# A change to a kernel

A Trainium2 kernel in Tile. Each change is traced through the code before it is run; then its result is given, and at the end why.

## The inputs

From the reference program:

~~~python
D_MODEL = 1024
BATCH = 1
SEQ = 1024
DEPTH = 1
DEC_BATCH = 1
DEC_SEQ = 32
PAST_LEN = 512
CHUNK = 64
N_META = 16
Q_BLOCK = 128
SB_HEADS = 8
SB_HEAD_DIM = 64
SB_WIDTH = SB_HEADS * SB_HEAD_DIM
HG_HEADS = 4
HG_HEAD_DIM = 128
HG_WIDTH = HG_HEADS * HG_HEAD_DIM
D_FF = 2816
EPS = 1e-6
IN_SPLITS = [SB_WIDTH, SB_WIDTH, SB_WIDTH, HG_WIDTH, HG_WIDTH, HG_WIDTH, HG_WIDTH, D_MODEL, D_MODEL]
N_IN = sum(IN_SPLITS)
kernel_name = 'streaming_stickbreak_hgrn2_macaron'
_drawn_inputs = setup_inputs
def setup_inputs(seed: int = 0) -> dict:
    key = jax.random.key(seed)
    ks = jax.random.split(key, 32)
    nrm = lambda k, s, sc: jax.random.normal(k, s, jnp.float32) * sc
    gain = lambda k, s: 1.0 + 0.02 * jax.random.normal(k, s, jnp.float32)
    L_cache = N_META + PAST_LEN
    return {
        'x_prompt': nrm(ks[0], (BATCH, SEQ, D_MODEL), 1.0),
        'x_sample': nrm(ks[1], (DEC_BATCH, DEC_SEQ, D_MODEL), 1.0),
        'cache_sb_k': nrm(ks[2], (DEPTH, DEC_BATCH, L_cache, SB_HEADS, SB_HEAD_DIM), 1.0),
        'cache_sb_v': nrm(ks[3], (DEPTH, DEC_BATCH, L_cache, SB_HEADS, SB_HEAD_DIM), 1.0),
        'state_hgrn': nrm(ks[4], (DEPTH, DEC_BATCH, HG_HEADS, HG_HEAD_DIM, HG_HEAD_DIM), 0.5),
        'meta_tokens': nrm(ks[5], (N_META, D_MODEL), 1.0),
        'ffn1_norm': gain(ks[6], (DEPTH, D_MODEL)),
        'ffn1_w_gate': nrm(ks[7], (DEPTH, D_MODEL, D_FF), D_MODEL ** -0.5),
        'ffn1_w_up': nrm(ks[8], (DEPTH, D_MODEL, D_FF), D_MODEL ** -0.5),
        'ffn1_w_down': nrm(ks[9], (DEPTH, D_FF, D_MODEL), D_FF ** -0.5),
        'mix_norm': gain(ks[10], (DEPTH, D_MODEL)),
        'w_in': nrm(ks[11], (DEPTH, D_MODEL, N_IN), D_MODEL ** -0.5),
        'b_gate': nrm(ks[12], (DEPTH, 2 * D_MODEL), 0.02),
        'hg_lb_logits': nrm(ks[13], (DEPTH + 1, HG_WIDTH), 0.1),
        'hg_out_norm': gain(ks[14], (DEPTH, HG_WIDTH)),
        'w_branch_a': nrm(ks[15], (DEPTH, SB_WIDTH, D_MODEL), SB_WIDTH ** -0.5),
        'w_branch_b': nrm(ks[16], (DEPTH, HG_WIDTH, D_MODEL), HG_WIDTH ** -0.5),
        'w_out': nrm(ks[17], (DEPTH, D_MODEL, D_MODEL), D_MODEL ** -0.5),
        'ffn2_norm': gain(ks[18], (DEPTH, D_MODEL)),
        'ffn2_w_gate': nrm(ks[19], (DEPTH, D_MODEL, D_FF), D_MODEL ** -0.5),
        'ffn2_w_up': nrm(ks[20], (DEPTH, D_MODEL, D_FF), D_MODEL ** -0.5),
        'ffn2_w_down': nrm(ks[21], (DEPTH, D_FF, D_MODEL), D_FF ** -0.5),
        'final_norm': gain(ks[22], (D_MODEL,)),
    }
def setup_inputs(seed=0):
    import zlib
    import numpy as np
    out = dict(_drawn_inputs(seed))
    spreads = {}
    factors = {'ffn1_norm': 5.47,
     'b_gate': 22.554,
     'hg_out_norm': 64.0,
     'ffn2_norm': 8.0,
     'final_norm': 7.965,
     'cache_sb_k': 8.0,
     'cache_sb_v': 6.738}
    for name, (base, spread) in spreads.items():
        noise = np.random.default_rng([zlib.crc32(name.encode()), seed]).standard_normal(out[name].shape)
        drawn = base * np.exp(spread * noise) if base else spread * noise
        out[name] = __import__('jax').numpy.asarray(drawn.astype(out[name].dtype))
    for name, factor in factors.items():
        out[name] = (out[name] * factor).astype(out[name].dtype)
    return out
~~~

## The kernel

This version passes the check below. Parts that the changes do not touch are left out, as marked.

~~~python
from contextlib import ExitStack
import numpy as np
import concourse.bass as bass
import concourse.tile as tile
from concourse import mybir
from concourse._compat import with_exitstack
F32 = mybir.dt.float32
F32R = mybir.dt.float32r
BF16 = mybir.dt.bfloat16
AF = mybir.ActivationFunctionType
ALU = mybir.AluOpType
AX = mybir.AxisListType
P = 128
D = 1024
KC = D // P
N_META = 16
SEQ = 1024
NS = 32
T = N_META + SEQ + NS
SAMP0 = N_META + SEQ
TT = ((0, 400), (400, 384), (784, 288))
TD = ((16, 384), (400, 384), (784, 288))
TW = 400
D_FF = 2816
FC = D_FF // P
SB_HEADS = 8
HD = 64
HG = 4
L_CACHE = 528
EPS = 1e-6
NEG = -1.0e30
COL_QA, COL_KA, COL_VA, COL_ZF, COL_IH, COL_QH, COL_G, COL_GA, COL_GB = (
    0, 512, 1024, 1536, 2048, 2560, 3072, 3584, 4608)
BL = 32
GW = 384
LEVELS = (64, 32, 16, 8, 4, 2, 1)
NF = len(LEVELS) - 1
FLOOR = 2.0 ** -63
def _constants():
    ident = np.eye(P, dtype=np.float32)
    ones = np.ones((P, P), np.float32)
    i = np.arange(P)
    causal = np.where(i[None, :] < i[:, None], 0.0, NEG).astype(np.float32)
    sample = np.tile(causal[:NS, :NS], (4, 1))
    s = np.arange(BL)
    masks = []
    for L in LEVELS[2:]:
        same = (s[:, None] // (2 * L)) == (s[None, :] // (2 * L))
        left = (s[:, None] // L) % 2 == 0
        right = (s[None, :] // L) % 2 == 1
        masks.append((same & left & right).astype(np.float32))
    masks.append(np.eye(BL, dtype=np.float32))
    masks = np.tile(np.stack(masks, 1).reshape(BL, NF * BL), (4, 1))
    reset = np.ones((P, GW), np.float32)
    reset[:, ::P] = 0.0
    return np.ascontiguousarray(
        np.concatenate([ident, ones, causal, sample, masks, reset], 1))
C_ID, C_ON, C_CA, C_SM, C_HG, C_RS, C_END = (
    0, 128, 256, 384, 416, 416 + NF * BL, 416 + NF * BL + GW)
BANKS = {"mm": 2, "z": 4, "tr": 1, "o": 1}
def rev(ap):
    last = ap.ap[-1]
    return bass.AP(ap.tensor, ap.offset + (last[1] - 1) * last[0],
                   [list(x) for x in ap.ap[:-1]] + [[-last[0], last[1]]])
@with_exitstack
def tile_encoder_step(ctx, tc, x_prompt, x_sample, cache_k, cache_v, state_hgrn, meta_tokens,
# ... lines 67 to 71 left out
    V, A, G, PE = nc.vector, nc.scalar, nc.gpsimd, nc.tensor
    table = {"set": None, "used": []}
    order = mybir.DependencyInfo(mybir.DependencyClass.NoSync, mybir.DependencyReason.DATA)
    def functions(name):
        load = A.preload_act_table_set(name).ins
        for i in table["used"]:
            tc.add_manual_dep(load, i.name, order, reason="table")
        table["set"], table["used"], table["name"] = load, [], name
    def act(out, in_, func, **more):
        i = A.activation(out, in_, func, **more).ins
        tc.add_manual_dep(i, table["set"].name, order, reason="table")
        table["used"].append(i)
    base = ctx.enter_context(tc.tile_pool(name="base", bufs=1))
    wp = ctx.enter_context(tc.tile_pool(name="wp", bufs=3))
    psum = ctx.enter_context(tc.tile_pool(name="psum", bufs=2, space=bass.MemoryType.PSUM))
    dram = ctx.enter_context(tc.tile_pool(name="dram", bufs=1, space=bass.MemoryType.DRAM))
    rot = [0]
    def bank(tag=None, rotate=False):
        if rotate:
            tag = ("mm", "z", "mm", "z", "tr", "z", "o", "z")[rot[0] % 8]
            rot[0] += 1
        return psum.tile([P, 512], F32, tag=tag, name=f"ps_{tag}", bufs=BANKS[tag])
    cst = base.tile([P, C_CA], F32, name="cst")
    nc.sync.dma_start(cst, const[:, :C_CA])
    cst2 = base.tile([P, C_END - C_CA], F32, name="cst2")
# ... lines 97 to 102 left out
    gains = base.tile([P, 3, KC], F32, name="gains")
    nc.gpsimd.dma_start(gains[:, 0, :], ffn1_norm[0].rearrange("(k p) -> p k", p=P))
    identb = base.tile([P, P], BF16, name="identb")
    causalb = base.tile([P, P], BF16, name="causalb")
    epsb = base.tile([P, 1], F32, name="epsb")
    V.memset(epsb, EPS)
    oneb = base.tile([P, 1], F32, name="oneb")
    V.memset(oneb, 1.0)
    functions("natural_log_exp_and_others")
    class Wide:
        def __init__(self, tag, dt):
            self.tiles = [base.tile([P, KC, n], dt, tag=f"{tag}{j}", name=f"{tag}{j}")
                          for j, (_, n) in enumerate(TT)]
        def __getitem__(self, key):
            p, k, s = key
            for tile_, (t0, n) in zip(self.tiles, TT):
                if t0 <= s.start and s.stop <= t0 + n:
                    return tile_[p, k, s.start - t0:s.stop - t0]
            raise IndexError(s)
    big = Wide
    def weights(parts, own=None):
        raw = wp.tile([P, D], F32, tag="raw", name="raw", bufs=2)
        n = 0
        for src, k in parts:
            m = src.shape[-1]
            dst = raw[:, n:n + k * m]
            if k > 1:
                nc.sync.dma_start(dst.rearrange("p (k m) -> p k m", k=k),
                                  src.rearrange("(k p) m -> p k m", p=P))
            else:
                nc.sync.dma_start(dst, src)
            n += k * m
        if own is None:
            hi = wp.tile([P, D], F32R, tag="whi", name="whi")
            lo = wp.tile([P, D], F32R, tag="wlo", name="wlo")
        else:
            hi, lo = own()
        A.activation(hi, raw, AF.Copy)
        V.tensor_tensor(lo, raw, hi.bitcast(F32), op=ALU.subtract)
        return hi, lo
    mark = [None]
    def products(ps, n, terms):
        last = len(terms) - 1
        for j, (wh, wl, xh, xl) in enumerate(terms):
            PE.matmul(ps[:, :n], wh, xh, start=(j == 0), stop=False)
            PE.matmul(ps[:, :n], wh, xl, start=False, stop=False)
            mark[0] = PE.matmul(ps[:, :n], wl, xh, start=False, stop=(j == last)).ins
    def ktile(w, k):
        return w[:, k * P:(k + 1) * P]
    def split(dst_h, dst_l, src):
        A.activation(dst_h, src, AF.Copy)
        V.tensor_tensor(dst_l, src, dst_h.bitcast(F32), op=ALU.subtract)
    width = [TW]
    def normalise(pool, srcs, xh, xl, j, R, t0, n):
        s = slice(t0, t0 + n)
        for k in range(KC):
            g = gains[:, j, k:k + 1]
            A.activation(xh[:, k, s], srcs[k], AF.Copy, scale=g)
            V.scalar_tensor_tensor(xl[:, k, s], srcs[k], g, xh[:, k, s].bitcast(F32),
                                   op0=ALU.mult, op1=ALU.subtract)
        tots = []
        for first, last, eng in ((0, 5, G), (5, KC, V)):
            tot = pool.tile([P, width[0]], F32, tag="tot", name="tot", bufs=2)
            A.activation(tot[:, :n], srcs[first], AF.Square)
            for k in range(first + 1, last):
                sq = pool.tile([P, width[0]], F32, tag="sq", name="sq", bufs=2)
                A.activation(sq[:, :n], srcs[k], AF.Square)
                eng.tensor_tensor(tot[:, :n], tot[:, :n], sq[:, :n], op=ALU.add)
            tots.append(tot)
        def finish():
            ps = bank(rotate=True)
            PE.matmul(ps[:, :n], ones, tots[0][:, :n], start=True, stop=False)
            PE.matmul(ps[:, :n], ones, tots[1][:, :n], start=False, stop=True)
            scale_rows(pool, ps, R, t0, n)
        waiting.append(finish)
    waiting = []
    def finish_one():
        while waiting:
            waiting.pop(0)()
    def scale_rows(pool, ps, R, t0, n):
        s = slice(t0, t0 + n)
        ms = pool.tile([P, width[0]], F32, tag="ms", name="ms", bufs=1)[:, :n]
        y = pool.tile([P, width[0]], F32, tag="ys", name="ys", bufs=1)[:, :n]
        A.activation(ms, ps[:, :n], AF.Identity, scale=1.0 / D, bias=epsb)
        act(y, ms, AF.Ln)
        act(y, y, AF.Exp, scale=-0.5)
        G.tensor_tensor(ms, ms, y, op=ALU.mult)
        G.tensor_tensor(ms, ms, y, op=ALU.mult)
        G.tensor_scalar(ms, ms, -0.5, 1.5, op0=ALU.mult, op1=ALU.add)
        G.tensor_tensor(R[:, s], y, ms, op=ALU.mult)
    def chunks(acc, t0, n):
        return [acc[:, k, t0:t0 + n] for k in range(KC)]
    def silu(g):
        if table["name"] != "silu_and_others":
            functions("silu_and_others")
        act(g, g, AF.Silu)
    def ffn(pool, tiles, acc, xh, xl, R, w_gate, w_up, w_down, own, final, after, first, before, later=None):
        narrow = first is not tiles
        def gate_up(c):
            gh, gl = weights([(w_gate[0][:, c * P:(c + 1) * P], KC)])
            uh, ul = weights([(w_up[0][:, c * P:(c + 1) * P], KC)])
            mh = pool.tile([P, T], F32R, tag="mh", name="mh", bufs=4)
            ml = pool.tile([P, T], F32R, tag="ml", name="ml", bufs=4)
            if c == 0:
                before(None, 0)
            for t0, n in tiles if c else first:
                s = slice(t0, t0 + n)
                if c == 0:
                    before(t0, n)
                pg = bank("tr") if narrow and c == 0 else bank(rotate=True)
                products(pg, n, [(ktile(gh, k), ktile(gl, k), xh[:, k, s], xl[:, k, s]) for k in range(KC)])
                if narrow and c == 0:
                    with tc.issue_after(mark[0]):
                        before(t0, n, "gate")
                g = pool.tile([P, width[0]], F32, tag="g", name="g", bufs=3)
                V.tensor_tensor(g[:, :n], pg[:, :n], R[:, s], op=ALU.mult)
                silu(g[:, :n])
                G.tensor_tensor(g[:, :n], g[:, :n], R[:, s], op=ALU.mult)
                pu = bank("o") if narrow and c == 0 else bank(rotate=True)
                products(pu, n, [(ktile(uh, k), ktile(ul, k), xh[:, k, s], xl[:, k, s]) for k in range(KC)])
                V.tensor_tensor(g[:, :n], pu[:, :n], g[:, :n], op=ALU.mult)
                split(mh[:, s], ml[:, s], g[:, :n])
            return mh, ml
        def down(cs, mids, last):
            ws = [weights([(w_down[0][c * P:(c + 1) * P, :], 1)], own) for c in cs]
            def one(m, t0, n):
                s = slice(t0, t0 + n)
                ps = bank(rotate=True)
                products(ps, n, [(ktile(wh, m), ktile(wl, m), mh[:, s], ml[:, s])
                                 for (wh, wl), (mh, ml) in zip(ws, mids)])
                V.scalar_tensor_tensor(acc[:, m, s], ps[:, :n], 0.5, acc[:, m, s], op0=ALU.mult, op1=ALU.add)
            if last:
                for t0, n in tiles:
                    for m in range(KC):
                        one(m, t0, n)
                    after(t0, n)
            else:
                for m in range(KC):
                    for t0, n in tiles:
                        one(m, t0, n)
        mids = {}
        for c in range(FC):
            mids[c] = gate_up(c)
            if c == 2 and later:
                later()
            if c % 2 == 0 and c >= 2:
                down((c - 2, c - 1), [mids.pop(c - 2), mids.pop(c - 1)], False)
        functions(final)
        down((FC - 2, FC - 1), [mids.pop(FC - 2), mids.pop(FC - 1)], True)
    acc = big("acc", F32)
    xh, xl = big("xh", F32R), big("xl", F32R)
    R = base.tile([P, T], F32, tag="R", name="R")
    x1_dram = dram.tile([P, KC, T], F32, name="x1_dram")
    gate_dram = dram.tile([16, P, T], F32, name="gate_dram")
    with tc.tile_pool(name="f1", bufs=2) as pool:
        parts = [(meta_tokens, 0, N_META)]
        parts += [(x_prompt[0, j * P:(j + 1) * P, :], N_META + j * P, P) for j in range(8)]
        parts += [(x_sample[0], SAMP0, NS)]
        slots = ["dh", "dh", "dl", "dl", "mh", "mh", "ml", "ml", "mh", "ml"]
        depth = {"mh": 4, "ml": 4, "dh": 2, "dl": 2}
        loaded = {}
        def load(t0, n):
            loaded[t0] = []
            for src, c, r in parts:
                if t0 <= c < t0 + n:
                    tag = slots.pop(0)
                    xt = pool.tile([P, D], F32, tag=tag, name="xt", bufs=depth[tag])
                    nc.sync.dma_start(xt[:r], src)
                    loaded[t0].append((xt, c - t0, r))
        def start(t0, n, at=None):
            if t0 is None:
                for t, w in TT[1::-1]:
                    load(t, w)
                return
            j = [t for t, _ in TT].index(t0)
            if at == "gate":
                if j == 2:
                    for t, w in TT[::-1]:
                        statistics(t, w)
                elif j == 1:
                    columns(0, 0, 5)
                return
            if j == 2:
                columns(2, 0, KC)
                columns(1, 0, 5)
            else:
                with tc.issue_after(mark[0]):
                    columns(j, 5, KC)
        def columns(j, first, last):
            t0, n = TT[j]
            s = slice(t0, t0 + n)
            for k in range(first, last):
                ps = bank("mm" if k == 4 else "z")
                g = gains[:, 0, k:k + 1]
                for xt, c, r in loaded[t0]:
                    PE.transpose(ps[:, c:c + r], xt[:r, k * P:(k + 1) * P], ident[:r, :r])
                A.activation(xh[:, k, s], ps[:, :n], AF.Copy, scale=g)
                V.scalar_tensor_tensor(xl[:, k, s], ps[:, :n], g, xh[:, k, s].bitcast(F32),
                                       op0=ALU.mult, op1=ALU.subtract)
                if k % 2:
                    A.activation(acc[:, k, s], ps[:, :n], AF.Copy)
                else:
                    V.tensor_copy(acc[:, k, s], ps[:, :n])
        def statistics(t0, n):
            m = len(loaded[t0])
            ss = pool.tile([P, 3, 4], F32, tag="ss", name="ss")
            V.memset(ss, 1.0)
            for j, (xt, c, r) in enumerate(loaded[t0]):
                for h in range(2):
                    junk = pool.tile([P, width[0]], F32, tag="sq", name="sq", bufs=2)
                    A.activation(junk.bitcast(BF16)[:r, :512], xt[:r, h * 512:(h + 1) * 512], AF.Square,
                                 accum_out=ss[:r, h, j:j + 1])
            ms, y, r1 = ss[:, 0, :m], ss[:, 1, :m], ss[:, 2, :m]
            V.tensor_tensor(ms, ms, y, op=ALU.add)
            V.tensor_scalar(ms, ms, 1.0 / D, EPS, op0=ALU.mult, op1=ALU.add)
            act(y, ms, AF.Ln)
            act(y, y, AF.Exp, scale=-0.5)
            V.tensor_tensor(r1, y, y, op=ALU.mult)
            V.tensor_tensor(ms, ms, r1, op=ALU.mult)
            V.tensor_scalar(ms, ms, -0.5, 1.5, op0=ALU.mult, op1=ALU.add)
            V.tensor_tensor(r1, y, ms, op=ALU.mult)
            ps = bank("mm")
            diag = pool.tile([P, width[0]], F32, tag="tot", name="tot", bufs=2)
            for j, (xt, c, r) in enumerate(loaded[t0]):
                G.tensor_scalar(diag[:r, c:c + r], ident[:r, :r], r1[:r, j:j + 1], None, op0=ALU.mult)
                PE.matmul(ps[:, c:c + r], ones[:r], diag[:r, c:c + r], start=True, stop=True)
            A.activation(R[:, t0:t0 + n], ps[:, :n], AF.Copy)
        def own():
            hi = pool.tile([P, D], F32R, tag="dh", name="dh", bufs=2)
            lo = pool.tile([P, D], F32R, tag="dl", name="dl", bufs=2)
            return hi, lo
        load(*TT[2])
        xh1, xl1 = big("xh", F32R), big("xl", F32R)
        R1 = base.tile([P, T], F32, tag="R", name="R")
        def constants():
            nc.sync.dma_start(cst2, const[:, C_CA:])
            for j, g in ((1, mix_norm), (2, ffn2_norm)):
                nc.sync.dma_start(gains[:, j, :], g[0].rearrange("(k p) -> p k", p=P))
            nc.sync.dma_start(bg, b_gate[0].rearrange("(k p) -> p k", p=P))
            nc.sync.dma_start(hgn, hg_out_norm[0].rearrange("(k p) -> p k", p=P))
            for l in range(2):
                nc.sync.dma_start(lg[:, l, :], hg_lb_logits[l].rearrange("(k p) -> p k", p=P))
        bg = base.tile([P, 16], F32, name="bg")
        hgn = base.tile([P, HG], F32, name="hgn")
        lg = base.tile([P, 2, HG], F32, name="lg")
        def after1(t0, n):
            nc.sync.dma_start(x1_dram[:, :, t0:t0 + n], acc[:, :, t0:t0 + n])
            finish_one()
            normalise(pool, chunks(acc, t0, n), xh1, xl1, 1, R1, t0, n)
        ffn(pool, TT, acc, xh, xl, R, ffn1_w_gate, ffn1_w_up, ffn1_w_down, own,
            "natural_log_exp_and_others", after1, TT[::-1], start, constants)
        oab = big("acc", F32)
        xh, xl, R = xh1, xl1, R1
        def project(col, evac, tiles=TT):
            project_all([(col, evac)], tiles)
        def project_all(units, tiles=TT, rotate=False, between=None):
            ws = [weights([(w_in[0][:, col:col + P], KC)]) for col, _ in units]
            pending = []
            for t0, n in tiles:
                for (wh, wl), (_, evac) in zip(ws, units):
                    ps = bank("mm", rotate=rotate)
                    products(ps, n, [(ktile(wh, k), ktile(wl, k), xh[:, k, t0:t0 + n], xl[:, k, t0:t0 + n])
                                     for k in range(KC)])
                    if pending:
                        pending.pop()()
                    later = evac(ps, t0, n)
                    if later:
                        pending.append(later)
                if between:
                    between()
            if pending:
                pending.pop()()
        def zf_unit(h):
            def evac(ps, t0, n):
                z = oab[:, h, t0:t0 + n]
                V.tensor_tensor(z, ps[:, :n], R[:, t0:t0 + n], op=ALU.mult)
                act(z, z, AF.Sigmoid)
            return COL_ZF + h * P, evac
        project_all([zf_unit(h) for h in range(3)], TT, True, finish_one)
    def gate_unit(pool, j):
        def evac(ps, t0, n):
            st = pool.tile([P, GW], F32, tag="gst", name="gst", bufs=2)
            V.tensor_tensor(st[:, :n], ps[:, :n], R[:, t0:t0 + n], op=ALU.mult)
            nc.sync.dma_start(gate_dram[j, :, t0:t0 + n], st[:, :n])
        project(COL_GA + j * P, evac, TD)
    units = list(range(16))
    fill = (1, 1, 1, 1, 1, 1, 1, 1, 1, 1, 0, 0)
    between = (1, 1, 1, 0)
    with tc.tile_pool(name="hg", bufs=1) as pool:
        def g_unit(h):
            def evac(ps, t0, n):
                st = pool.tile([P, GW], F32, tag="gst", name="gst", bufs=2)
                sg = oab[:, 4 + h, t0:t0 + n]
                V.tensor_tensor(sg, ps[:, :n], R[:, t0:t0 + n], op=ALU.mult)
                act(st[:, :n], sg, AF.Sigmoid)
                V.scalar_tensor_tensor(sg, sg, hgn[:, h:h + 1], st[:, :n], op0=ALU.mult, op1=ALU.mult)
            return COL_G + h * P, evac
        project_all([zf_unit(3)], TT, True)
        for h in range(HG):
            project_all([g_unit(h)], TD, True)
        functions("natural_log_exp_and_others")
        lmax = base.tile([P, HG], F32, name="lmax")
        V.tensor_tensor(lmax, lg[:, 0, :], lg[:, 1, :], op=ALU.max)
# ... lines 406 to 408 left out
        lsum = base.tile([P, HG], F32, name="lsum")
# ... lines 410 to 413 left out
        lb = base.tile([P, HG], F32, name="lb")
        V.tensor_tensor(lb, lg[:, 0, :], lg[:, 1, :], op=ALU.add)
        V.tensor_tensor(lb, lb, lg[:, 0, :], op=ALU.subtract)
        omlb = base.tile([P, HG], F32, name="omlb")
        V.tensor_scalar(omlb, lb, -1.0, 1.0, op0=ALU.mult, op1=ALU.add)
        scs = [pool.tile([P, P], F32, name=f"sc{j}") for j in range(2)]
# ... lines 420 to 422 left out
        def head_units(h):
            qs, ivs, ims = heads.setdefault(h, ([], [], []))
            def evac_q(ps, t0, n):
                q = pool.tile([P, GW], F32, tag="q", name="q", bufs=4)
                V.tensor_tensor(q[:, :n], ps[:, :n], R[:, t0:t0 + n], op=ALU.mult)
                qs.append(q)
            project(COL_QH + h * P, evac_q, TD)
            def evac_i(ps, t0, n):
                ih = pool.tile([P, TW], F32, tag="ih", name="ih", bufs=2)
                V.tensor_tensor(ih[:, :n], ps[:, :n], R[:, t0:t0 + n], op=ALU.mult)
                def rows():
                    pt = bank("tr")
                    iv = pool.tile([P, GW], F32, tag="iv", name="iv", bufs=4)
                    r0, npr = (N_META if t0 == 0 else 0), (n // P)
# ... lines 437 to 443 left out
                    if n != GW:
                        im = pool.tile([NS, P], F32, tag="im", name="im", bufs=3)
                        A.activation(im[:w], pt[:w, 3 * P:], AF.Copy)
                        ims.append(im)
                return rows
            project(COL_IH + h * P, evac_i)
        head_units(0)
        for h in range(HG):
            qs, ivs, ims = heads.pop(h)
            S = None
            for g, (t0, n) in enumerate(TT):
                if g == 2 and h + 1 < HG:
                    head_units(h + 1)
                r0 = N_META if g == 0 else 0
# ... lines 458 to 460 left out
                f = pool.tile([P, TW], F32, tag="f", name="f", bufs=2)
                V.tensor_scalar(f[:, :n], oab[:, h, t0:t0 + n], omlb[:, h:h + 1], lb[:, h:h + 1],
                                op0=ALU.mult, op1=ALU.add)
                kg = pool.tile([P, TW], F32, tag="kg", name="kg", bufs=2)
                G.tensor_scalar(kg[:, :n], f[:, :n], -1.0, 1.0, op0=ALU.mult, op1=ALU.add)
                lf = pool.tile([P, TW], F32, tag="lf", name="lf")
                V.tensor_scalar(lf[:, :n], f[:, :n], FLOOR, None, op0=ALU.max)
                V.tensor_scalar(f[:, :n], f[:, :n], FLOOR, 1.0 / FLOOR, op0=ALU.min, op1=ALU.mult)
                act(lf[:, :n], lf[:, :n], AF.Ln)
                act(f[:, :n], f[:, :n], AF.Ln)
                V.tensor_tensor(lf[:, :n], lf[:, :n], f[:, :n], op=ALU.add)
                b = pool.tile([P, TW], F32, tag="b", name="b", bufs=2)
# ... lines 473 to 477 left out
                for l, L in enumerate(LEVELS):
                    w = wr // (2 * L) * (2 * L)
                    nb = w // (2 * L)
                    m = pool.tile([P, GW], F32, tag="m", name=f"m{l}", bufs=10)
                    def view(a, o=0):
                        return a[:, o:o + w].rearrange("p (n h l) -> p n h l", h=2, l=L)
                    mv, bv, qv, kv = view(m), view(b, r0), view(q), view(kg, r0)
                    mid = bv[:, :, 0, L - 1:L].to_broadcast([P, nb, L])
# ... lines 486 to 495 left out
                eb = pool.tile([P, TW], F32, tag="eb", name="eb", bufs=2)
                act(eb[:, :n], b[:, :n], AF.Exp)
                qe = pool.tile([P, GW], F32, tag="qe", name="qe")
                V.tensor_tensor(qe[:, :wr], q[:, :wr], eb[:, r0:n], op=ALU.mult)
                kd = pool.tile([P, TW], F32, tag="kd", name="kd")
# ... lines 501 to 503 left out
                V.tensor_tensor(kd3, b3[:, :, P - 1:P].to_broadcast([P, npr, P]), b3, op=ALU.subtract)
                odd = (0, N_META) if g == 0 else (n - NS, NS) if g == 2 else None
                if odd:
                    c, w = odd
# ... lines 508 to 510 left out
                G.tensor_tensor(kd[:, :n], kd[:, :n], kg[:, :n], op=ALU.mult)
                pt = bank("tr")
                kt = pool.tile([P, 4 * P], F32, tag="kt", name="kt", bufs=2)
                for j in range(npr):
# ... lines 515 to 521 left out
                def scores(pp, c, blocks):
                    for l in range(NF):
                        for i in range(blocks):
# ... lines 525 to 528 left out
                            PE.matmul(pp[i * BL:(i + 1) * BL, (l + 3) * BL:(l + 4) * BL], left, right,
                                      start=True, stop=True)
                    rows = blocks * BL
                    pm = pool.tile([P, NF * BL], F32, tag="pm", name="pm", bufs=2)
                    V.tensor_tensor(pm[:rows], pp[:rows, 3 * BL:(NF + 3) * BL], hmask[:rows], op=ALU.mult)
                    sd = pool.tile([P, BL], F32, tag="sd", name="sd", bufs=2)
# ... lines 535 to 560 left out
                def state():
                    return pool.tile([P, P], F32, tag="S", name="S", bufs=4)
                if g == 0:
                    S = state()
                    V.tensor_copy(S, pU[:, 3 * P:])
                po = bank("o" if g % 2 == 0 else "z")
                for j in range(npr):
# ... lines 568 to 576 left out
                    S = new
                if g == 2:
# ... lines 579 to 581 left out
                    Sin = pool.tile([P, P], F32, tag="s0", name="s0")
# ... lines 583 to 591 left out
                sq = pool.tile([P, GW], F32, tag="gst", name="sq", bufs=2)
# ... lines 593 to 595 left out
                xs = pool.tile([P, GW], F32, tag="xs", name="xs")
                y = pool.tile([P, GW], F32, tag="y", name="y")
# ... lines 598 to 611 left out
    with tc.tile_pool(name="at", bufs=1) as pool:
        pairs, samp = {}, {}
        def raw(p, col, c, tiles=TT):
            f = pool.tile([P, T], F32, tag="raw", name="raw", bufs=3)
            def evac(ps, t0, n):
                V.scalar_tensor_tensor(f[:, t0:t0 + n], ps[:, :n], c, R[:, t0:t0 + n],
                                       op0=ALU.mult, op1=ALU.mult)
            project(col + p * P, evac, tiles)
            return f
        def keep(f):
            t = pool.tile([P, NS], F32, tag="keep", name="keep", bufs=8)
            A.activation(t, f[:, SAMP0:SAMP0 + NS], AF.Copy)
            return t
        def pair_q(p):
            f = raw(p, COL_QA, HD ** -0.5, TD)
            pairs[p] = [f]
            samp[p] = [keep(f)]
        def pair_k(p):
            f = raw(p, COL_KA, 1.0)
            rows_out(p, f, o_pk, o_sk, None, None)
            pairs[p].append(f)
            samp[p].append(keep(f))
        def pair_v(p):
            f = raw(p, COL_VA, 1.0)
            vt = pool.tile([P, 9, P], F32, tag="vt", name="vt", bufs=2)
            vs = pool.tile([NS, P], F32, tag="vs", name="vs", bufs=4)
            rows_out(p, f, o_pv, o_sv, vt, vs)
            pairs[p].append(vt)
            samp[p].append(vs)
        def halves(f, spans, name):
            hi = pool.tile([P, SAMP0], F32R, tag=name + "h", name=name + "h")
            lo = pool.tile([P, SAMP0], F32R, tag=name + "l", name=name + "l")
            return [(hi, lo, f, a, b) for a, b in spans]
        def rows_out(p, src, dp, ds, vt, vs):
            hs = slice(2 * p, 2 * p + 2)
            for g in range(2):
# ... lines 648 to 653 left out
                else:
                    dst = pool.tile([P, 4, P], F32, tag="kt", name="kt", bufs=1)
# ... lines 656 to 666 left out
            else:
                dm = pool.tile([N_META, P], F32, tag="km", name="km")
                dsm = pool.tile([NS, P], F32, tag="ks", name="ks")
# ... lines 670 to 676 left out
        for p in range(4):
# ... lines 678 to 684 left out
            def weigh(zp, rows, n, carry):
                zz = zp[:rows, :n]
                ab = pool.tile([P, 512], F32, tag="ab", name="ab", bufs=2)
# ... lines 688 to 691 left out
                sm = pool.tile([P, 512], F32, tag="sm", name="sm", bufs=3)
# ... lines 693 to 695 left out
                at = pool.tile([P, 512], F32, tag="aa", name="aa", bufs=2)
# ... lines 697 to 699 left out
            def flip(at, rows, cols):
# ... lines 701 to 703 left out
                out = pool.tile([P, 512], F32, tag="aT", name="aT", bufs=2)
# ... lines 705 to 717 left out
            for i in range(8):
# ... lines 719 to 725 left out
                if i % 4 == 0:
                    po = bank("o")
                oc = (i % 4) * P
                carry = [None, None]
                for k0, k1 in pieces:
                    w = k1 - k0
                    cols = [] if k0 else [(0, N_META)]
                    cols += [(c, P) for c in range(0 if k0 else N_META, w, P)]
                    zps = [bank("z"), bank("z")]
                    diag = k1 == n
                    qc, kc = slice(N_META + i * P, N_META + (i + 1) * P), slice(k0, k1)
                    for j, (a, b) in enumerate(((qh, kh), (qh, kl), (ql, kh))):
                        for e in range(2):
                            rs = slice(e * HD, (e + 1) * HD)
                            PE.matmul(zps[e][:, :w], a[rs, qc], b[rs, kc], start=(j == 0),
                                      stop=(j == 2 and not diag))
                    if diag:
                        for e in range(2):
                            PE.matmul(zps[e][:, w - P:w], identb, causalb, start=False, stop=True)
                    aTs = []
                    for e in range(2):
                        at, carry[e] = weigh(zps[e], P, w, carry[e])
                        aTs.append(flip(at, P, cols))
                    for j, (c, kw) in enumerate(cols):
                        vi = 8 if kw < P else (k0 + c - N_META) // P
                        for e in range(2):
                            rs = slice(e * HD, (e + 1) * HD)
                            PE.matmul(po[rs, oc:oc + P], vt[:kw, vi, rs], aTs[e][:kw, j * P:(j + 1) * P],
                                      start=(k1 == n and j == 0), stop=(k0 == 0 and j == len(cols) - 1))
                if p < 3 and i in (2, 4, 6):
                    (pair_q, pair_k, pair_v)[i // 2 - 1](p + 1)
                if i % 4 == 3:
# ... lines 758 to 762 left out
        for p in range(4):
            hs = slice(2 * p, 2 * p + 2)
            qs, ks, vs = samp[p]
            kc = pool.tile([P, 5, P], F32, tag="raw", name="kc", bufs=3)
            vc = pool.tile([P, 5, P], F32, tag="vt", name="vc", bufs=2)
# ... lines 768 to 772 left out
            kcT = pool.tile([P, L_CACHE], F32, tag="qh", name="kcT")
            ps = bank("tr")
            for j in range(4):
                PE.transpose(ps[:, j * P:(j + 1) * P], kc[:, j, :], ident)
            A.activation(kcT[:, 0:512], ps, AF.Copy)
            ps = bank("tr")
            PE.transpose(ps[:, :N_META], kc[:N_META, 4, :], ident[:N_META, :N_META])
            V.tensor_copy(kcT[:, 512:528], ps[:, :N_META])
            if p % 2 == 0:
                zs = pool.tile([P, 560], F32, tag="kt", name="zs")
            for e in range(2):
                rs = slice(e * HD, (e + 1) * HD)
                r0 = 64 * (p % 2) + 32 * e
                zp = bank("z")
                PE.matmul(zp[r0:r0 + 32, :512], qs[rs], kcT[rs, 0:512], start=True, stop=True)
                V.tensor_copy(zs[r0:r0 + 32, 0:512], zp[r0:r0 + 32, :512])
                zp = bank("z")
                PE.matmul(zp[r0:r0 + 32, :N_META], qs[rs], kcT[rs, 512:528], start=True, stop=True)
                PE.matmul(zp[r0:r0 + 32, N_META:N_META + NS], qs[rs], ks[rs], start=True, stop=True)
                V.tensor_copy(zs[r0:r0 + 32, 512:528], zp[r0:r0 + 32, :N_META])
                V.tensor_tensor(zs[r0:r0 + 32, 528:560], zp[r0:r0 + 32, N_META:N_META + NS],
                                smask[r0:r0 + 32, :], op=ALU.add)
            samp[p] = (vc, vs)
            if p % 2 == 1:
                po = bank("o")
                a1, carry = weigh(zs[:, 512:560], P, 48, None)
                T1 = flip(a1, P, [(0, N_META), (N_META, NS)])
                a0, _ = weigh(zs[:, 0:512], P, 512, carry)
                T0 = flip(a0, P, [(c, P) for c in range(0, 512, P)])
                for pp_ in (p - 1, p):
                    vc_, vs_ = samp.pop(pp_)
                    for e in range(2):
                        rs = slice(e * HD, (e + 1) * HD)
                        r0 = 64 * (pp_ % 2) + 32 * e
                        oc = (pp_ % 2) * NS
                        out = po[rs, oc:oc + NS]
                        PE.matmul(out, vs_[:, rs], T1[:NS, P + r0:P + r0 + 32], start=True, stop=False)
                        PE.matmul(out, vc_[:N_META, 4, rs], T1[:N_META, r0:r0 + 32], start=False, stop=False)
                        for j in range(4):
# ... lines 812 to 816 left out
    functions("sigmoid_and_others")
    oh, ol = big("xh", F32R), big("xl", F32R)
    for t0, n in TD:
        for k in range(KC):
            split(oh[:, k, t0:t0 + n], ol[:, k, t0:t0 + n], oab[:, k, t0:t0 + n])
    width[0] = GW
    with tc.tile_pool(name="f2", bufs=2) as pool:
        acc = big("acc", F32)
        for t0, n in TD:
            nc.sync.dma_start(acc[:, :, t0:t0 + n], x1_dram[:, :, t0:t0 + n])
        def merge(m):
            wh, wl = weights([(w_branch_a[0][:, m * P:(m + 1) * P], 4), (w_branch_b[0][:, m * P:(m + 1) * P], 4)])
            mh = pool.tile([P, T], F32R, tag="mh", name="mh", bufs=4)
            ml = pool.tile([P, T], F32R, tag="ml", name="ml", bufs=4)
            ga = pool.tile([P, T], F32, tag="ga", name="ga")
            gb = pool.tile([P, T], F32, tag="gb", name="gb")
            for j, g in ((m, ga), (8 + m, gb)):
                nc.sync.dma_start(g[:, N_META:], gate_dram[j, :, N_META:])
                act(g[:, N_META:], g[:, N_META:], AF.Sigmoid, bias=bg[:, j:j + 1])
            for t0, n in TD:
                s = slice(t0, t0 + n)
                for k0, g in ((0, ga), (4, gb)):
                    ps = bank(rotate=True)
                    products(ps, n, [(ktile(wh, k), ktile(wl, k), oh[:, k, s], ol[:, k, s])
                                     for k in range(k0, k0 + 4)])
                    V.tensor_tensor(g[:, s], ps[:, :n], g[:, s], op=ALU.mult)
                G.tensor_tensor(ga[:, s], ga[:, s], gb[:, s], op=ALU.add)
                split(mh[:, s], ml[:, s], ga[:, s])
            return mh, ml
        xh2, xl2 = big("xh", F32R), big("xl", F32R)
        R2 = base.tile([P, T], F32, tag="R", name="R")
        def out_block(cs, mids, last):
            ws = [weights([(w_out[0][c * P:(c + 1) * P, :], 1)]) for c in cs]
            def one(m, t0, n):
                s = slice(t0, t0 + n)
                ps = bank(rotate=True)
                products(ps, n, [(ktile(wh, m), ktile(wl, m), mh[:, s], ml[:, s])
                                 for (wh, wl), (mh, ml) in zip(ws, mids)])
                V.tensor_tensor(acc[:, m, s], ps[:, :n], acc[:, m, s], op=ALU.add)
            if last:
                for t0, n in TD:
                    for m in range(KC):
                        one(m, t0, n)
                    finish_one()
                    normalise(pool, chunks(acc, t0, n), xh2, xl2, 2, R2, t0, n)
            else:
                for m in range(KC):
                    for t0, n in TD:
                        one(m, t0, n)
        mids = {}
        for m in range(KC):
            mids[m] = merge(m)
            if m % 2 == 0 and m >= 2:
                out_block((m - 2, m - 1), [mids.pop(m - 2), mids.pop(m - 1)], False)
        functions("natural_log_exp_and_others")
        out_block((6, 7), [mids.pop(6), mids.pop(7)], True)
        gfin = pool.tile([P, D], F32, tag="gb", name="gfin")
        nc.sync.dma_start(gfin, final_norm[None, :].to_broadcast([P, D]))
        ready = [0]
        def after2(t0, n):
            while ready[0] < 9:
# ... lines 878 to 882 left out
                yt = pool.tile([P, D], F32, tag="ga", name="yt")
                ss = pool.tile([P, 2], F32, tag="ss", name="ss")
                junk = pool.tile([P, 512], F32, tag="junk", name="junk", bufs=1)
                pss = []
                for hf in range(2):
                    ps = bank(rotate=True)
                    for k in range(4):
                        PE.transpose(ps[:r, k * P:(k + 1) * P], acc[:, 4 * hf + k, c0:c0 + r], ident)
                    A.activation(junk[:r], ps[:r], AF.Square, accum_out=ss[:r, hf:hf + 1])
                    pss.append(ps)
                rs = pool.tile([P, 1], F32, tag="rs", name="rs")
                V.tensor_tensor(rs[:r], ss[:r, 0:1], ss[:r, 1:2], op=ALU.add)
                act(rs[:r], rs[:r], AF.Sqrt, scale=1.0 / D, bias=epsb[:r])
                V.reciprocal(rs[:r], rs[:r])
                for hf in range(2):
                    cs = slice(hf * 512, (hf + 1) * 512)
                    V.scalar_tensor_tensor(yt[:r, cs], pss[hf][:r], rs[:r], gfin[:r, cs],
                                           op0=ALU.mult, op1=ALU.mult)
                if j < 8:
                    nc.sync.dma_start(y_prompt[0, j * P:(j + 1) * P, :], yt)
                else:
                    nc.sync.dma_start(y_sample[0], yt[:NS])
        def pending(t0, n):
            if t0 == TD[1][0]:
                finish_one()
        ffn(pool, TD, acc, xh2, xl2, R2, ffn2_w_gate, ffn2_w_up, ffn2_w_down, None,
            "sqrt_and_others", after2, TD, pending)
_INS = ["x_prompt", "x_sample", "cache_sb_k", "cache_sb_v", "state_hgrn", "meta_tokens",
        "ffn1_norm", "ffn1_w_gate", "ffn1_w_up", "ffn1_w_down", "mix_norm", "w_in", "b_gate",
        "hg_lb_logits", "hg_out_norm", "w_branch_a", "w_branch_b", "w_out",
        "ffn2_norm", "ffn2_w_gate", "ffn2_w_up", "ffn2_w_down", "final_norm"]
_OUTS = [(1, SEQ, D), (1, NS, D), (1, 1, N_META + SEQ, SB_HEADS, HD), (1, 1, N_META + SEQ, SB_HEADS, HD),
         (1, 1, HG, P, P), (1, 1, NS, SB_HEADS, HD), (1, 1, NS, SB_HEADS, HD), (1, 1, HG, P, P)]
def kernel(**inputs):
    import concourse.bacc as _bacc
    from concourse.bass_utils import run_bass_kernel_spmd as _run
    nc = _bacc.Bacc("TRN2", target_bir_lowering=False, num_devices=1)
    arrays, args = {}, []
    for name in _INS + ["const"]:
        a = _constants() if name == "const" else np.ascontiguousarray(inputs[name])
        arrays[f"in_{name}_dram"] = a
        args.append(nc.dram_tensor(f"in_{name}_dram", a.shape, mybir.dt.from_np(a.dtype), kind="ExternalInput").ap())
    for i, shape in enumerate(_OUTS):
        args.append(nc.dram_tensor(f"out_{i}_dram", shape, F32, kind="ExternalOutput").ap())
    with tile.TileContext(nc) as tc:
        tile_encoder_step(tc, *args)
    r = _run(nc, [arrays], core_ids=[0])
    return tuple(r.results[0][f"out_{i}_dram"] for i in range(len(_OUTS)))
~~~

## The check

Each version is built for the chip and then run in the instruction-level simulator with its race detector on. The run must end, and the outputs must be finite and agree with the reference within bounds. A version can fail by a data race, a semaphore race, a deadlock, NaN or inf, wrong values, a read of memory that it has not written, or a refusal by the build. The simulator fills memory that was never written with NaN and refuses most reads of bytes that still belong to an earlier tile. Tile gives a tile its slot at its first write; tiles of one tag take their slots in the order in which the code first writes them, while other ready work may be reordered; a deadlock over slots is found when the kernel is built.

## Change 1, to the kernel above

~~~diff
--- before.py
+++ after.py
@@ -209,7 +209,7 @@
                 s = slice(t0, t0 + n)
                 if c == 0:
                     before(t0, n)
-                pg = bank("tr") if narrow and c == 0 else bank(rotate=True)
+                pg = bank("mm" if n == 384 else "tr") if narrow and c == 0 else bank(rotate=True)
                 products(pg, n, [(ktile(gh, k), ktile(gl, k), xh[:, k, s], xl[:, k, s]) for k in range(KC)])
                 if narrow and c == 0:
                     with tc.issue_after(mark[0]):
@@ -218,7 +218,7 @@
                 V.tensor_tensor(g[:, :n], pg[:, :n], R[:, s], op=ALU.mult)
                 silu(g[:, :n])
                 G.tensor_tensor(g[:, :n], g[:, :n], R[:, s], op=ALU.mult)
-                pu = bank("o") if narrow and c == 0 else bank(rotate=True)
+                pu = bank("mm" if n == 384 else "o") if narrow and c == 0 else bank(rotate=True)
                 products(pu, n, [(ktile(uh, k), ktile(ul, k), xh[:, k, s], xl[:, k, s]) for k in range(KC)])
                 V.tensor_tensor(g[:, :n], pu[:, :n], g[:, :n], op=ALU.mult)
                 split(mh[:, s], ml[:, s], g[:, :n])
@@ -276,10 +276,9 @@
                 return
             j = [t for t, _ in TT].index(t0)
             if at == "gate":
-                if j == 2:
+                if j == 1:
                     for t, w in TT[::-1]:
                         statistics(t, w)
-                elif j == 1:
                     columns(0, 0, 5)
                 return
             if j == 2:
@@ -292,7 +291,7 @@
             t0, n = TT[j]
             s = slice(t0, t0 + n)
             for k in range(first, last):
-                ps = bank("mm" if k == 4 else "z")
+                ps = bank("mm" if k == 4 and j != 0 else "z")
                 g = gains[:, 0, k:k + 1]
                 for xt, c, r in loaded[t0]:
                     PE.transpose(ps[:, c:c + r], xt[:r, k * P:(k + 1) * P], ident[:r, :r])
~~~

### Trace

1. Hunks in order.
 - Hunk 1: `pg` in the first gate/up unit takes tag `mm` (2 banks) when `n == 384`, else `tr` (1 bank).
 - Hunk 2: `pu` does the same, with `o` (1 bank) as the other tag.
 - Hunk 3: in `start(..., "gate")`, the loop over `statistics` moves from `j == 2` to `j == 1`, ahead of `columns(0, 0, 5)`. It touches `R`, `ss`, `sq`, `tot` and `mm` banks.
 - Hunk 4: `columns(0, ...)` at `k == 4` takes `z` (4 banks) in place of `mm`.

2. Hunk 1, trips. The first `ffn` call passes `tiles = TT` and `first = TT[::-1]`. The reversed slice is a new tuple, so `narrow = first is not tiles` is True. At `c == 0` the trips are (784, 288), (400, 384), (0, 400), so `pg` takes `tr`, `mm`, `tr`. Width 384 fits the 512 fp32 words of one bank. The second call passes `TD` as both arguments, so `narrow` is False and `rotate` is kept there, even though `TD` has widths of 384. TensorE writes and VectorE reads these banks, which is legal.

3. Does `pg` in `mm` at trip 2 starve the three `statistics` banks? The only reader of `pg` is `V.tensor_tensor(g[:, :n], pg[:, :n], R[:, s], op=ALU.mult)`, which needs `R[:, 400:784]`. The moved loop runs `TT[::-1]`: its bank for 784 can use the second slot and is released by `A.activation(R[:, t0:t0 + n], ps[:, :n], AF.Copy)`. The bank for 400 can then reuse that slot, and its copy feeds `pg`'s reader. With slots drawn from a free pool, no cycle is shown. A strict alternation of slots would be another matter, and the printed lines do not settle it.

4. Hunk 2: `pu` at trip 2 takes `mm` after `pg` and the three statistics banks. All of those have readers that precede or do not depend on `pu`. At trips 1 and 3 `pu` is in `o`, whose reader is `V.tensor_tensor(g[:, :n], pu[:, :n], g[:, :n], op=ALU.mult)`. No cycle follows.

5. Hunk 3: who writes `R` before its first read? Trip 1 by hand:
 - `before(784, 288)` has `at=None` and `j = 2`, so it runs `columns(2, 0, KC)` and `columns(1, 0, 5)`. `columns` writes `xh`, `xl` and `acc`, and never `R`.
 - `pg = bank("tr")` and `products` follow.
 - `before(784, 288, "gate")` has `j = 2`. The new test is `if j == 1:`, so nothing is issued before `return`.
 - Next comes `V.tensor_tensor(g[:, :n], pg[:, :n], R[:, s], op=ALU.mult)` with `s = 784:1072`.

6. Could another line have written `R[:, 784:1072]`? `R = base.tile([P, T], F32, tag="R", name="R")` only declares it. The setup calls `before(None, 0)`, which goes first to `constants()` for `before` at `ffn`'s level or to `start`; by the argument order `before` is `start` and `later` is `constants`. That call therefore runs `load` for two tiles and returns. `load(*TT[2])` fills only `xt` tiles. `R1` is a separate tile of the same tag and is written by `scale_rows` after the FFN. The sole writer of this `R` is the last line of `statistics`, and its first call is now in trip 2.

7. Could scheduling move the `statistics` of trip 2 ahead of that read? The read is traced before the write, so the dependence recorded between them is write-after-read: the write must wait for the read. Reordering ready work cannot reverse it. The next lines of trip 1 also read the same range: `G.tensor_tensor(g[:, :n], g[:, :n], R[:, s], op=ALU.mult)`. Thus the first two uses of `R` precede every write on every schedule. Since a tile gets its slot at its first write, the tile has no written slot at all at that read.

8. Trips 2 and 3 for completeness. At `j = 1` the gate call writes all three ranges of `R` before the reads for 400 and 0, so those two are in order. Loads for all three tiles exist by then, since `load(*TT[2])` and `before(None, 0)` precede them. Only the 784 range is read early.

9. Hunk 4: `columns(0, 0, 5)` now takes `z` for k = 0 to 4, five requests on four slots. Each is drained by the `xh`, `xl` and `acc` evacuations, so it recycles. `columns(0, 5, KC)` already used `z` for every k. `columns(1, ...)` and `columns(2, ...)` keep `mm` at `k == 4`. This closes.

10. Weighing. The bank retagging shows no definite cycle. The displaced `statistics` leaves the first gate multiplication reading `R[:, 784:1072]` with no prior writer, on every schedule. The simulator's NaN fill would spread onward if the read were admitted, but the read itself comes first. The expected failure is a read of memory never written, reported at the build or at that instruction.

Verdict before the run: it reads memory that it has not written, or goes out of bounds (chance of passing: 2 in 100).

### Result

The version read memory that it had not written, or went out of bounds.

~~~text
RuntimeError: Attempt to read data for sbuf tensor R_87 (id: 22) accessed memory that's uninitialized
~~~

## Why change 1 failed

Another version passed the same check. Against the failing version (the hunks that bear on the fault; 2 others are left out):

~~~diff
--- before.py
+++ after.py
@@ -196,32 +196,35 @@
         if table["name"] != "silu_and_others":
             functions("silu_and_others")
         act(g, g, AF.Silu)
-    def ffn(pool, tiles, acc, xh, xl, R, w_gate, w_up, w_down, own, final, after, first, before, later=None):
-        narrow = first is not tiles
+    def ffn(pool, tiles, acc, xh, xl, R, w_gate, w_up, w_down, own, final, after, opening, later=None):
         def gate_up(c):
             gh, gl = weights([(w_gate[0][:, c * P:(c + 1) * P], KC)])
             uh, ul = weights([(w_up[0][:, c * P:(c + 1) * P], KC)])
             mh = pool.tile([P, T], F32R, tag="mh", name="mh", bufs=4)
             ml = pool.tile([P, T], F32R, tag="ml", name="ml", bufs=4)
-            if c == 0:
-                before(None, 0)
-            for t0, n in tiles if c else first:
+            def dot(wh, wl, t0, n, tag):
                 s = slice(t0, t0 + n)
-                if c == 0:
-                    before(t0, n)
-                pg = bank("mm" if n == 384 else "tr") if narrow and c == 0 else bank(rotate=True)
-                products(pg, n, [(ktile(gh, k), ktile(gl, k), xh[:, k, s], xl[:, k, s]) for k in range(KC)])
-                if narrow and c == 0:
-                    with tc.issue_after(mark[0]):
-                        before(t0, n, "gate")
+                ps = bank(tag, rotate=tag is None)
+                products(ps, n, [(ktile(wh, k), ktile(wl, k), xh[:, k, s], xl[:, k, s]) for k in range(KC)])
+                return ps
+            def gate(t0, n, tag=None):
+                return dot(gh, gl, t0, n, tag)
+            def up(t0, n, tag=None):
+                return dot(uh, ul, t0, n, tag)
+            def finish(pg, pu, t0, n):
+                s = slice(t0, t0 + n)
                 g = pool.tile([P, width[0]], F32, tag="g", name="g", bufs=3)
                 V.tensor_tensor(g[:, :n], pg[:, :n], R[:, s], op=ALU.mult)
                 silu(g[:, :n])
                 G.tensor_tensor(g[:, :n], g[:, :n], R[:, s], op=ALU.mult)
-                pu = bank("mm" if n == 384 else "o") if narrow and c == 0 else bank(rotate=True)
-                products(pu, n, [(ktile(uh, k), ktile(ul, k), xh[:, k, s], xl[:, k, s]) for k in range(KC)])
                 V.tensor_tensor(g[:, :n], pu[:, :n], g[:, :n], op=ALU.mult)
                 split(mh[:, s], ml[:, s], g[:, :n])
+            if c == 0:
+                opening(gate, up, finish)
+            else:
+                for t in tiles:
+                    pg = gate(*t)
+                    finish(pg, up(*t), *t)
             return mh, ml
         def down(cs, mids, last):
             ws = [weights([(w_down[0][c * P:(c + 1) * P, :], 1)], own) for c in cs]
@@ -269,24 +272,27 @@
                     xt = pool.tile([P, D], F32, tag=tag, name="xt", bufs=depth[tag])
                     nc.sync.dma_start(xt[:r], src)
                     loaded[t0].append((xt, c - t0, r))
-        def start(t0, n, at=None):
-            if t0 is None:
-                for t, w in TT[1::-1]:
-                    load(t, w)
-                return
-            j = [t for t, _ in TT].index(t0)
-            if at == "gate":
-                if j == 1:
-                    for t, w in TT[::-1]:
-                        statistics(t, w)
-                    columns(0, 0, 5)
-                return
-            if j == 2:
-                columns(2, 0, KC)
-                columns(1, 0, 5)
-            else:
-                with tc.issue_after(mark[0]):
-                    columns(j, 5, KC)
+        def start(gate, up, finish):
+            for t in TT[1::-1]:
+                load(*t)
+            columns(2, 0, KC)
+            columns(1, 0, 5)
+            p2 = gate(*TT[2], "tr"), up(*TT[2], "o")
+            with tc.issue_after(mark[0]):
+                columns(1, 5, KC)
+            pg = gate(*TT[1], "mm")
+            with tc.issue_after(mark[0]):
+                for t in TT[::-1]:
+                    statistics(*t)
+            finish(*p2, *TT[2])
+            with tc.issue_after(mark[0]):
+                columns(0, 0, 5)
+            pu = up(*TT[1], "mm")
+            finish(pg, pu, *TT[1])
+            with tc.issue_after(mark[0]):
+                columns(0, 5, KC)
+            pg = gate(*TT[0], "tr")
+            finish(pg, up(*TT[0], "o"), *TT[0])
         def columns(j, first, last):
             t0, n = TT[j]
             s = slice(t0, t0 + n)
~~~

At `c == 0` the first `ffn` walks `TT[::-1]`, so trip 1 is (784, 288). The edit changes `if j == 2:` to `if j == 1:` in the "gate" branch, and trip 1 then issues no `statistics`. The next instruction traced, `V.tensor_tensor(g[:, :n], pg[:, :n], R[:, s], op=ALU.mult)`, reads `R[:, 784:1072]`.

The only writer of this `R` is `A.activation(R[:, t0:t0 + n], ps[:, :n], AF.Copy)`, now first issued in trip 2. A write traced after a read must wait for it, so no reordering helps. The message names `R_87` but neither the instruction nor the range; this multiply is the likely reader.

The rule, from the check and the message, is that most reads of SBUF, a VectorE multiply's among them, need an earlier write of those bytes through the same tile. The passing kernel met it by running all three `statistics` in trip 1's gate call, ahead of the multiply.

The repair splits `finish` from `gate` and `up`, and the new `start` issues `statistics` for every tile before `finish(*p2, *TT[2])`. That cures the order rather than silencing the check.

A chip would be harmed (not run): no instruction supplies the row scales before the multiply, so by the code columns 784 to 1071 of the first chunk's `mh` and `ml` would be scaled by whatever bytes lie there.

The trace in hindsight. The forecast was right. Steps 5 to 7 decided it: the sole writer of `R` is traced in trip 2, after trip 1's reads. Step 6 holds two false statements. "goes first to `constants()`" is wrong: `before` is `start`, and `constants` is `later`, called at `c == 2`; the same step then says so. "written by `scale_rows` after the FFN" is wrong: `after1` calls `finish_one()` inside the last `down`, so `R1` is first written while `ffn` is still running. Neither touches the cause. Step 3 left slot order in `mm` open; a deadlock over slots is found at the build, and the failing version got as far as a refused read in the run, so it had none. The passing version also puts `pg`, three statistics banks and `pu` in `mm` in that order, and it builds, which settles the doubt for that version.

To carry over. When a producer call is moved to a later trip of a loop that walks its tiles in reverse, list for the trip it left each read of the produced tile and find a write traced before it.
